# A change to a kernel

A Trainium2 kernel in raw Bass. Each change is traced through the code before it is run; then its result is given, and at the end why.

## The inputs

From the reference program:

~~~python
D_MODEL = 1024
BATCH = 1
SEQ = 256
DEPTH = 2
DN_HEAD_DIM = 128
DN_HEADS = D_MODEL // (2 * DN_HEAD_DIM)
DN_WIDTH = DN_HEADS * DN_HEAD_DIM
DN_CONV = 5
DN_CHUNK = 64
HG_EXPAND = 128
HG_HEAD_DIM = 128
HG_HEADS = D_MODEL // (2 * HG_HEAD_DIM)
HG_KEY_WIDTH = HG_HEADS * HG_EXPAND
HG_VAL_WIDTH = HG_HEADS * HG_HEAD_DIM
HG_CHUNK = 32
D_FF = 2816
FFN_CONV = 3
EPS = 1e-6
IN_SIZES = (3 * DN_WIDTH, DN_WIDTH, 2 * DN_HEADS, 2 * DN_HEADS,
            HG_KEY_WIDTH, HG_KEY_WIDTH, HG_KEY_WIDTH, HG_VAL_WIDTH, HG_VAL_WIDTH,
            D_MODEL, D_MODEL)
IN_COLS = 4 * DN_WIDTH + 4 * DN_HEADS + 3 * HG_KEY_WIDTH + 2 * HG_VAL_WIDTH + 2 * D_MODEL
HEAD_DIM = 64
N_HEADS = D_MODEL // HEAD_DIM
A_KV_HEADS = 4
CMP_BLOCK = 32
CMP_STRIDE = 16
CMP_HIDDEN = 256
SEL_BLOCK = 64
N_SELECT = 16
WINDOW_A = 512
QUERY_BLOCK = 128
B_KV_HEADS = 2
WINDOW_B = 128
N_A_LAYERS = max(1, DEPTH // 2)
CONV_WIDTH = 3
ROPE_THETA = 10000.0
NEG = -1e30
FORCE = 1e6
def setup_inputs(seed=0):
    out = dict(first_inputs(seed))
    for name, value in second_inputs(seed + 1).items():
        if name != "x":
            out[name + "_2"] = value
    return out
def setup_inputs(seed=0):
    import zlib
    import numpy as np
    out = dict(_drawn_inputs(seed))
    spreads = {}
    factors = {'dn_norm': 4.406,
     'hg_norm': 4.816,
     'ffn_conv_bias': 3.147,
     'norm_attn_2': 6.011,
     'norm_ffn_2': 2.77,
     'kv_norm_2': 8.0,
     'b_sinks_2': 9.368,
     'ffn_conv_b_2': 2.82,
     'final_norm_2': 8.061}
    for name, (base, spread) in spreads.items():
        noise = np.random.default_rng([zlib.crc32(name.encode()), seed]).standard_normal(out[name].shape)
        drawn = base * np.exp(spread * noise) if base else spread * noise
        out[name] = jnp.asarray(drawn.astype(out[name].dtype))
    for name, factor in factors.items():
        out[name] = (out[name] * factor).astype(out[name].dtype)
    return out
~~~

## The kernel

This version passes the check below. Parts that the changes do not touch are left out, as marked.

~~~python
import numpy as np
from contextlib import ExitStack
import concourse.bass as bass
from concourse import mybir
F = mybir.dt.float32
R = mybir.dt.float32r
U8 = mybir.dt.uint8
ALU = mybir.AluOpType
ACT = mybir.ActivationFunctionType
AX = mybir.AxisListType.X
NEG = -1e30
EPS = 1e-6
NRAW = 3
NWS = 3
DFF_T = 22
def par_layout():
    at, n = {}, 0
    for name, w in [("mix_norm", 16), ("ffn_norm", 16), ("final_norm", 8), ("norm_attn_2", 16),
# ... lines 19 to 22 left out
        at[name] = n
        n += w
    return at, n
# ... lines 26 to 37 left out
    def up(self, *key, of=None):
        self.n += self.by
        if key:
            self.value[key] = self.n
        if of is not None:
            of.append((self.h, self.n))
        return self.h, self.by
# ... lines 45 to 60 left out
    def give(self, *key):
        self.free.append((self.bank[key], key))
# ... lines 63 to 70 left out
        self.e, self.seen = e, {}
    def wait_ge(self, h, v):
        if v > self.seen.get(id(h), 0):
            self.seen[id(h)] = v
            self.e.wait_ge(h, v)
# ... lines 76 to 80 left out
class Half:
    def __init__(self, tile, at):
        self.tile, self.at = tile, at
    def __getitem__(self, key):
        rows, cols = key
        k, o = divmod(cols.start, 256)
        at = k * 512 + self.at + o
        return self.tile[rows, at:at + cols.stop - cols.start]
def program(nc, a):
    P_AT, P_W = par_layout()
    ctx = ExitStack()
    with ctx:
# ... lines 93 to 98 left out
        WH, WL = sb("WH", NWS * 2048, R), sb("WL", NWS * 2048, R)
# ... lines 100 to 112 left out
        with nc.sbuf_tensor("SB", [128, 13312], F) as SB:
# ... lines 114 to 117 left out
        with nc.sbuf_tensor("SA", [128, 11280], F) as SA:
# ... lines 119 to 122 left out
        ps = Banks([ctx.enter_context(nc.psum_tensor(f"PS{i}", [128, 512], F)) for i in range(8)])
        P, A, V, G = (line(f"s_{name}_done") for name in ("pe_group", "act", "dve", "pool"))
# ... lines 125 to 147 left out
        NORM = {"m0": ("mix_norm", 0), "m1": ("mix_norm", 8), "f0": ("ffn_norm", 0), "f1": ("ffn_norm", 8),
                "g0": ("norm_ffn_2", 0), "g1": ("norm_ffn_2", 8), "sk": ("kv_norm_2", 0), "s": ("norm_attn_2", 8)}
        def norm_gain(st, k):
            if st == "n":
                return WFN[:, k:k + 1]
            name, at = NORM[st]
            return par(name, at + k)
# ... lines 155 to 198 left out
        def raw(i):
            return RAW[:, slot[i] * 2048:slot[i] * 2048 + plan[i][1]]
        def half(W, i):
            s = (i % NWS) * 2048
            return W[:, s:s + plan[i][1]]
# ... lines 204 to 206 left out
        it, hq = SA[:, 3072:4096], SA[:, 4096:5120]
# ... lines 208 to 274 left out
        Q = SA[:, 0:2048]
        KK, VB = SA[:, 2048:4096], SA[:, 6144:7168]
        RAWQ = SB[:, 4096:6144]
        SN = [SB[:, 12800:13312], SA[:, 8960:9472]]
        TN = [SA[:, 10496:11008], SA[:, 8192:8704]]
# ... lines 280 to 315 left out
        def tensor(e):
            w = Waits(e)
            use = iter(range(len(plan)))
# ... lines 319 to 327 left out
            def chunk():
                i = next(use)
                if i > 2:
                    w.wait_ge(*A["w hi", i])
                    w.wait_ge(*V["w lo", i])
                return i, half(WH, i), half(WL, i)
# ... lines 334 to 336 left out
            def feat(key, nk=8, st=None, width=256, xh=XH, xl=XL, xo=0, ready=x_halves, opens=None, at=6, begun=None, first=0):
                i, wh, wl = chunk() if begun is None else begun
                for g in range(0, width // 128, 2):
                    p = bank(*key, g // 2) if begun is None else ps[(*key, g // 2)]
                    for k in range(first, nk):
                        if k == at and opens is not None:
# ... lines 343 to 356 left out
            def block(key, at, k, st, xh, xl):
                i, wh, wl = at
# ... lines 359 to 409 left out
            def turned(key, width, buf, copied):
# ... lines 411 to 440 left out
            def mixer(l):
# ... lines 442 to 447 left out
                for c in range(6):
                    feat((st, "qkv", c), st=st, opens=st if c == 1 else None, at=3 if l else 6)
# ... lines 450 to 460 left out
                turned((st, "abT"), 16, abT, V["ab", st])
# ... lines 462 to 593 left out
                def half_chunk(key, half):
                    if half == 0:
                        open_[key] = (*chunk(), bank(*key))
                    i, wh, wl, p = open_[key]
                    for k in range(4 * half, 4 * half + 4):
# ... lines 599 to 605 left out
                    if half == 1:
# ... lines 607 to 609 left out
                def zproj(c, half):
                    half_chunk((st, "zp", c, 0), half)
                def gate(c, half):
                    half_chunk((st, "gate", c, 0), half)
# ... lines 614 to 623 left out
                def w_solve(d, j, rhs):
# ... lines 625 to 628 left out
                    w.wait_ge(*G["zeros", st])
# ... lines 630 to 794 left out
            def nsa():
# ... lines 796 to 832 left out
                turned((st, "glT"), 48, glT, V["gl", st])
# ... lines 834 to 858 left out
                def cmp_scores():
                    p = bank(st, "cs")
                    w.wait_ge(*V["KC"])
                    w.wait_ge(*V["rope q", st, 3])
                    for j in range(2):
                        for i in range(8):
                            c = (j * 8 + i) * 32
                            last = mm(p[:, c:c + 32], Q[:, i * 256 + j * 128:i * 256 + j * 128 + 128],
# ... lines 867 to 882 left out
                def scores(u):
                    t_, j = divmod(u, 2)
                    wd, g = 128 * (j + 1), t_ // 2
                    w.wait_ge(*V["rope q", st, t_ // 2])
                    for n in range(2):
                        w.wait_ge(*V["rope k", st, n])
                        w.wait_ge(*A["rope k", st, n])
                    for r in range(2):
                        o = v3(ps[st, "sc", u, r][:, 0:2 * wd], 2)
                        mm(o, Q[64 * r:64 * r + 64, t_ * 256 + j * 128:t_ * 256 + j * 128 + 128], unit_keys(g, r, wd), False, True) \
# ... lines 893 to 897 left out
                    for i in range(j + 1):
                        p = bank(st, "tu", u, i)
                        for c in range(4):
                            last = tr(p[:, c * 128:c * 128 + 128], pb[:, i * 512 + c * 128:i * 512 + c * 128 + 128])
                        last.then_inc(*P.up("ps", st, "tu", u, i))
                    for i in range(j + 1):
                        ps.give(st, "tu", u, i)
                def compressed(t_, first):
                    p = bank(st, "av", t_) if first else ps[st, "av", t_]
                    w.wait_ge(*V["VCp"])
                    w.wait_ge(*A["PcT"])
                    return mm(p[:, 0:256], VCp[:, t_ * 128:t_ * 128 + 128], PcT[:, t_ // 4 * 256:t_ // 4 * 256 + 256], first, not first)
                def av(u):
                    t_, j = divmod(u, 2)
                    g, pt = t_ // 2, PTn[j]
                    p = bank(st, "av", t_) if u == 0 else ps[st, "av", t_]
                    w.wait_ge(*A["v", 0])
                    w.wait_ge(*A["v", 1])
                    w.wait_ge(*A["pt", st, u])
                    for x in range(2):
                        for k in range(j + 1):
                            for r in range(2):
                                c = ((2 * r + x) * (j + 1) + k) * 128
                                last = mm(p[64 * r:64 * r + 64, j * 128:j * 128 + 128], v_block(x * 8 + k * 4 + g), pt[:, c:c + 128],
                                          (u, x, k) == (0, 0, 0), t_ > 0 and j == 1)
                    if u == 1:
                        last = compressed(0, False)
                    last.then_inc(*P.up("ps", st, "av", u))
                    if j:
                        ps.give(st, "av", t_)
                masked(0)
                for u in range(16 + 3):
                    if u < 16:
                        scores(u)
                        if u == 0:
                            q_chunk(3)
                        if 1 <= u < 3:
                            tokm((st, "v", u - 1), st)
                            ps.give(st, "v", u - 1)
                        if u == 1:
                            cmp_scores()
                    if 0 <= u - 2 < 16:
                        turn(u - 2)
                    if u == 3:
                        cmp_turn()
                    if u < 16:
                        for r in range(2):
                            ps.give(st, "sc", u, r)
                        if u == 2:
                            ps.give(st, "cs")
                    if u >= 5 and u % 2:
                        compressed((u - 3) // 2, True)
                    if u + 1 < 16:
                        masked(u + 1)
                    if u >= 3:
                        av(u - 3)
                project("no", "no", "g0", XH2, XL2)
            def swa():
                st = "s"
                feat((st, "kv"), st="sk", xh=XH2, xl=XL2)
                ps.give(st, "kv", 0)
                def heads_kv():
                    w.wait_ge(*A["kv"])
                    p = bank(st, "kvT")
                    for j in range(2):
                        last = tr(p[:, j * 128:j * 128 + 128], kv[:, 256 + j * 128:384 + j * 128])
                    last.then_inc(*P.up("ps", st, "kvT"))
# ... lines 965 to 971 stand in the diff
                q_chunk(1)
                q_chunk(2)
                P.note("fs", st)
                def masked(t_):
                    for r in range(2):
                        p = bank(st, "sc", t_, r)
# ... lines 978 to 984 stand in the diff
                    for j in range(2):
                        for r in range(2):
                            p, h = ps[st, "sc", t_, r], slice(64 * r, 64 * r + 64)
                            last = mm(p[:, 128 * j:128 + 256 * j], Q[h, t_ * 256 + j * 128:t_ * 256 + j * 128 + 128],
                                      KK[h, g * 256:g * 256 + 128 + 128 * j], False, j == 1)
                            if j:
                                last.then_inc(*P.up("ps", st, "sc", t_, r))
                def turn(t_):
                    pb = PBu[t_ % 3]
                    w.wait_ge(*V["weighed", st, t_])
                    for r in range(2):
                        p = bank(st, "tu", t_, r)
                        for c in range(3):
                            last = tr(p[:, c * 128:c * 128 + 128], pb[:, r * 384 + c * 128:r * 384 + c * 128 + 128])
                        last.then_inc(*P.up("ps", st, "tu", t_, r))
                    for r in range(2):
                        ps.give(st, "tu", t_, r)
                def av(t_):
                    p, g = bank(st, "av", t_), t_ // 4
                    w.wait_ge(*A["vs"])
                    w.wait_ge(*A["pt", st, t_])
                    pts = [PTu[t_ % 2][:, r * 384:r * 384 + 384] for r in range(2)]
                    for r, pt in enumerate(pts):
                        mm(p[64 * r:64 * r + 64, 0:256], v_block(g), pt[:, 0:256], True, False)
                    for r, pt in enumerate(pts):
                        last = mm(p[64 * r:64 * r + 64, 128:256], v_block(2 + g), pt[:, 256:384], False, True)
                    last.then_inc(*P.up("ps", st, "av", t_))
                    ps.give(st, "av", t_)
                masked(0)
                begun = None
                for t_ in range(8 + 3):
                    if t_ < 8:
                        scores(t_)
                        if t_ == 0:
                            q_chunk(3)
                    if t_ == 8:
                        begun = chunk()
                        bank("so", "out", 0, 0)
                    if t_ >= 8:
                        for k in (2 * t_ - 16, 2 * t_ - 15):
                            block(("so", "out", 0), begun, k, "so", XH2, XL2)
                    if 0 <= t_ - 2 < 8:
                        turn(t_ - 2)
# ... lines 1028 to 1033 stand in the diff
                        av(t_ - 3)
                project("so", "so", "g1", XH2, XL2, begun=begun, first=6)
            p = bank("warm")
            w.wait_ge(*V["ones"])
            for _ in range(10):
                mm(p[:, 0:128], ones, ones, True, True)
            ps.give("warm")
            P.note("sq", "m0")
            P.note("f0", "m0")
            for l in range(2):
                mixer(l)
                ffn(f"f{l}", "m1" if l == 0 else "n")
            nsa()
            ffn("g0", "s")
            swa()
            ffn("g1", "fin2")
        def scalar(e):
            w = Waits(e)
            at = {"use": 0, "split": 0}
            def act(out, x, f, *key, bias=0.0, scale=1.0, of=None):
                e.activation(out, x, f, bias=bias, scale=scale).then_inc(*A.up(*key, of=of))
            def cp(out, x, *key, of=None):
                e.copy(out, x).then_inc(*A.up(*key, of=of))
            def tables(name):
                e.preload_act_table_set(name)
            def waits(*pairs):
                for s in pairs:
                    w.wait_ge(*s)
            def split_to(c):
                while at["split"] <= min(c, len(plan) - 1):
                    i = at["split"]
                    at["split"] += 1
                    w.wait_ge(*s_raw[slot[i]]["raw", i])
                    if slot_before(i) is not None:
                        w.wait_ge(*P["w", slot_before(i)])
                    cp(half(WH, i), raw(i), "w hi", i)
            def chunk():
                at["use"] += 1
                split_to(at["use"] + NWS - 1)
            def square(st, n, added):
                waits(added, *fence("sq", st))
                act(SQ[n], X[:, 512 * n:512 * n + 512], ACT.Square, "sq", st, n)
            def rms(st):
                waits(P["ps", "sq", st], V["eps"], V["nw", st])
                act(rs, ps["sq", st][:, 0:256], ACT.Ln, "ln", st, bias=eps, scale=1.0 / 1024, of=ps.out("sq", st))
                w.wait_ge(*A["ln", st])
                act(rs, rs, ACT.Exp, "rs", st, scale=-0.5)
            def upper(st, n, added, free):
                waits(added, *free)
                for k in (2 * n, 2 * n + 1):
                    s = slice(k * 256, k * 256 + 256)
                    e.mul(halves_of(st)[0][:, s], X[:, s], norm_gain(st, k)).then_inc(*A.up("x hi", st, k))
            def project(st, nxt, free):
                A.note("sq", nxt)
                for c in range(4):
                    upper(nxt, c, V["x", st, c], free)
                    square(nxt, c, V["x", st, c])
                    chunk()
                A.note("nw", nxt)
                A.note("f0", nxt)
            def mixer(l):
                st = f"m{l}"
                f0 = fence("f0", st)
                def finish(c):
                    waits(V["conv", st, c], *f0)
                    act(qkv[c], CV[c % 2], ACT.Silu, "qkv", st, c)
                    if c < 4:
# ... lines 1101 to 1443 left out
            def low_sum(out, bank, *free):
                for j in range(2):
                    waits(P[("ps", *bank, j)], *free)
                    cp(out[:, j * 256:j * 256 + 256], ps[(*bank, j)][:, 256:512], "low sum", *bank, j, of=ps.out(*bank, j))
# ... lines 1448 to 1514 left out
            def turned_halves(st, name, i, width=512):
                w.wait_ge(*V[name + " in", st, i])
                if name == "q":
                    waits(*([V["rope q", st, i - 2]] if i > 1 else [V["rope k", st, 0 if st == "s" else i]]))
                for j in range(4):
                    cp(TN[i % 2][QUART[j], 0:width], SN[i % 2][QUART[j ^ 1], 0:width], name + " turned", st, i)
            def nsa():
# ... lines 1522 to 1534 left out
                def both_halves(n):
                    w.wait_ge(*V["rope k", st, n])
                    for h in range(2):
                        cp(KKv[HALF[1 - h], h:4:2, n], KKv[HALF[h], h:4:2, n], "rope k", st, n)
# ... lines 1539 to 1585 left out
                def av(u):
                    t_ = u // 2
                    if u % 2:
                        w.wait_ge(*P["ps", st, "av", u])
                        cp(XH2[:, t_ * 256:t_ * 256 + 256], ps[st, "av", t_][:, 0:256], "o hi", st, t_, of=ps.out(st, "av", t_))
                        A.note("x hi", "no", t_)
                for u in range(16 + 3):
                    if u == 1:
                        turned_halves(st, "q", 3)
                    if 1 <= u < 3:
                        soft(u)
                    if u == 1:
                        chunk()
                    if u == 2:
                        w.wait_ge(*V["pc in"])
                        o = PC.rearrange("p (h n) -> p h n", n=16)[:, :, 0:15]
                        act(o, o, ACT.Exp, "pc exp")
                    if 1 <= u < 3:
                        values(u - 1)
                    if 0 <= u - 2 < 16:
                        turn(u - 2)
                    if u == 0 or 3 <= u < 16:
                        soft(u)
                    if u == 3:
                        w.wait_ge(*P["ps", st, "pct"])
                        cp(PcT, ps[st, "pct"][:, :], "PcT", of=ps.out(st, "pct"))
                    if u >= 3:
                        av(u - 3)
                tables("natural_log_exp_and_others")
                project("no", "g0", fs)
            def swa():
                st = "s"
                f0 = fence("f0", st)
                chunk()
                waits(P["ps", st, "kv", 0], *f0)
                cp(kv, ps[st, "kv", 0][:, :], "kv", of=ps.out(st, "kv", 0))
                rms(st)
                def heads_kv():
                    waits(P["ps", st, "kvT"], V["rsT", st])
                    for j in range(2):
                        e.mul(VB[:, j * 128:j * 128 + 128], ps[st, "kvT"][:, j * 128:j * 128 + 128], rsT[:, j:j + 1]) \
                            .then_inc(*A.up("vs", of=ps.out(st, "kvT")))
                chunk()
                turned_halves(st, "k", 0, 256)
                heads_kv()
                tables("exp_and_others")
                w.wait_ge(*V["rope k", st, 0])
                for h in range(2):
                    cp(KK[HALF[1 - h], h * 256:h * 256 + 256], KK[HALF[h], h * 256:h * 256 + 256], "rope k", st, 0)
                turned_halves(st, "q", 0)
                chunk()
                turned_halves(st, "q", 1)
                A.note("fs", st)
                fs = fence("fs", st)
                def soft(t_):
                    s, pb = sts[t_ % 3], PBu[t_ % 3]
                    waits(*fs)
                    if t_ > 2:
                        w.wait_ge(*P["ps", st, "tu", t_ - 3, 1])
                    w.wait_ge(*V["max", st, t_])
                    for r in range(2):
                        for j, (lo, hi) in enumerate(((0, 128), (128, 384))):
                            i = 2 * r + j
                            e.activation(pb[:, r * 384 + lo:r * 384 + hi], ps[st, "sc", t_, r][:, lo:hi], ACT.Exp, bias=s[:, i:i + 1],
                                         accum_out=s[:, 4 + i:5 + i]).then_inc(*A.up("soft", st, t_, of=ps.out(st, "sc", t_, r)))
                    w.wait_ge(*V["sink in", st, t_])
                    act(s[:, 8:12], s[:, 8:12], ACT.Exp, "sink", st, t_)
# ... lines 1653 to 1659 stand in the diff
                def av(t_):
                    w.wait_ge(*P["ps", st, "av", t_])
                    cp(XH2[:, t_ * 256:t_ * 256 + 256], ps[st, "av", t_][:, 0:256], "o hi", st, t_, of=ps.out(st, "av", t_))
                    A.note("x hi", "so", t_)
                chunk()
                for t_ in range(8 + 3):
                    if 0 <= t_ - 2 < 8:
                        turn(t_ - 2)
                    if t_ < 8:
                        soft(t_)
                    if t_ == 8:
                        chunk()
                    if t_ >= 3:
                        av(t_ - 3)
                tables("natural_log_exp_and_others")
                project("so", "g1", fs)
            tables("natural_log_exp_and_others")
            w.wait_ge(*s_gain["gain"])
            A.note("sq", "m0")
            for n in range(4):
                upper("m0", n, s_x[n]["x"], [])
                s = slice(n * 512, n * 512 + 512)
                w.wait_ge(*s_first[n]["raw"])
                cp(half(WH, 0)[:, s], raw(0)[:, s], "w hi first", 0, n)
                if n == 3:
                    A.note("w hi", 0)
                if n in (1, 2):
                    square("m0", n - 1, s_x[n - 1]["x"])
            def quarters(i):
                w.wait_ge(*s_raw[slot[i]]["raw", i])
                for n in range(4):
                    s = slice(n * 512, n * 512 + 512)
                    cp(half(WH, i)[:, s], raw(i)[:, s], "w hi first", i, n)
                A.note("w hi", i)
            quarters(1)
            square("m0", 2, s_x[2]["x"])
            square("m0", 3, s_x[3]["x"])
            quarters(2)
            at["split"] = 3
            w.wait_ge(*s_par["par"])
            A.note("nw", "m0")
            A.note("f0", "m0")
            for l in range(2):
                mixer(l)
                ffn1(l)
            nsa()
            ffn2(0)
            swa()
            ffn2(1)
            rms("fin2")
        def vector(e):
            w = Waits(e)
            at = {"use": 0, "split": 0}
            def tt(out, x, y, op, *key, of=None):
                e.tensor_tensor(out, x, y, op).then_inc(*V.up(*key, of=of))
            def ts(out, x, s1, s2, op0, op1, *key, of=None):
                if op1 is None:
                    e.tensor_scalar(out, x, s1, None, op0).then_inc(*V.up(*key, of=of))
                else:
                    e.tensor_scalar(out, x, s1, s2, op0, op1).then_inc(*V.up(*key, of=of))
            def stt(out, x, s, y, op0, op1, *key, of=None):
                e.scalar_tensor_tensor(out=out, in0=x, scalar=s, in1=y, op0=op0, op1=op1).then_inc(*V.up(*key, of=of))
            def cp(out, x, *key, of=None):
                e.tensor_copy(out, x).then_inc(*V.up(*key, of=of))
            def waits(*pairs):
                for s in pairs:
                    w.wait_ge(*s)
            def low(out, x, hi, *key, of=None):
                tt(out, x, hi.bitcast(F), ALU.subtract, *key, of=of)
            def split_to(c):
                while at["split"] <= min(c, len(plan) - 1):
                    i = at["split"]
                    at["split"] += 1
                    w.wait_ge(*A["w hi", i])
                    low(half(WL, i), raw(i), half(WH, i), "w lo", i)
            def chunk(n=1):
                for _ in range(n):
                    at["use"] += 1
                    split_to(at["use"] + NWS - 2)
            def lower(st, n):
                xh, xl = halves_of(st)
                for k in (2 * n, 2 * n + 1):
                    s = slice(k * 256, k * 256 + 256)
                    w.wait_ge(*A["x hi", st, k])
                    stt(xl[:, s], X[:, s], norm_gain(st, k), xh[:, s].bitcast(F), ALU.mult, ALU.subtract, "x lo", st, k)
# ... lines 1745 to 1771 left out
            def scaled_both(out, bank, *key):
                for j in range(2):
                    o = out[:, j * 256:j * 256 + 256]
                    w.wait_ge(*A[("low sum", *bank, j)])
# ... lines 1776 to 1782 left out
            def lower_bounds():
# ... lines 1784 to 1788 left out
                for j in range(2):
                    tt(ex[:, 8 * j:8 * j + 8], lb[:, 8 * j:8 * j + 8], m, ALU.subtract, "lb in")
# ... lines 1791 to 1799 left out
                tt(LB[:, 0:8], ex[:, 0:8], ex[:, 0:8], ALU.subtract)
                w.wait_ge(*V["lb cum"])
                tt(LB[:, 8:16], x[:, 32:40], ex[:, 0:8], ALU.subtract, "lb raw")
                w.wait_ge(*V["lb raw"])
# ... lines 1804 to 1813 left out
            def mixer(l):
# ... lines 1815 to 1856 left out
                def f_log(c):
                    E_, L1, L2 = HT[c % 2]
                    w.wait_ge(*A["f l2", st, c])
                    tt(L2, L2, L1, ALU.subtract, "f log", st, c)
# ... lines 1861 to 1867 left out
                def k_out(c):
# ... lines 1869 to 1871 left out
                    for j in range(2):
                        i = 2 * c + j
                        ops = (ALU.add, ALU.subtract) if d else (ALU.subtract, ALU.add)
# ... lines 1875 to 1917 left out
                tt(bg, lb_, gc, ALU.subtract, "bg", st)
# ... lines 1919 to 1924 left out
                def dm_in(h, d):
                    c = 4 * d + h
                    p, dm = ps[st, "row", h, d], Dm[c % 2 + 2 * d]
                    minor, ms, at, m1 = (slice(0, 128), slice(128, 256), 1, "MF") if d == 0 else \
                        (slice(256, 384), slice(0, 128), 0, "MB")
                    waits(P["ps", st, "row", h, d], V["gc", st], V["k", st, 1], *([V["pair", st, h - 2, d]] if h > 1 else []))
                    stt(dm[:, minor], p[:, ms], gc[:, at, c:c + 1], cn(m1), ALU.subtract, ALU.min, "dm", st, h, d,
# ... lines 1932 to 1971 left out
                def z_in(n):
# ... lines 1973 to 1988 left out
                    tt(zv[:, :, :, 0:hf], refl, left[:, :, :, 0:hf], ALU.subtract)
                    tt(zv[:, :, :, hf:B], right[:, :, :, hf:B], refr, ALU.subtract, "z in", st, n)
# ... lines 1991 to 2021 left out
                def lower_y(c):
                    s = slice(c * 512, c * 512 + 512)
                    w.wait_ge(*A["y hi", st, c])
                    low(INL[:, s], O[:, s], INH[:, s], "y lo", st, c)
# ... lines 2026 to 2121 left out
                for c in range(2):
# ... lines 2123 to 2137 left out
                    for n in range(2):
# ... lines 2139 to 2141 left out
                        low(INL[:, sm], MG[n], INH[:, sm], "mg lo", st, c, n)
# ... lines 2143 to 2145 left out
            def down(st, nxt):
                V.note("sq", nxt)
                V.note("nw", nxt)
                def added_halves(f):
                    x, key = X[:, f * 256:f * 256 + 256], (st, "down", f)
                    w.wait_ge(*P["ps", *key])
                    tt(x, x, ps[key][:, 0:256], ALU.add, "x half", st, f, of=ps.out(*key))
                    w.wait_ge(*V["x half", st, f])
# ... lines 2154 to 2200 left out
            def ffn1(l):
# ... lines 2202 to 2207 left out
                def lower_in(c):
                    s = slice(c * 512, c * 512 + 512)
                    w.wait_ge(*A["in hi", st, c])
                    low(INL[:, s], F1[c % 3][:, 512:1024], INH[:, s], "in lo", st, c)
# ... lines 2212 to 2232 left out
            def ffn2(l):
# ... lines 2234 to 2239 left out
                def lower_in(c):
                    s = slice(c * 512, c * 512 + 512)
                    w.wait_ge(*A["in hi", st, c])
                    low(INL[:, s], F2[c % 3][:, 1024:1536], INH[:, s], "in lo", st, c)
# ... lines 2244 to 2271 left out
            def rope_in(st, name, i, x, out, cos, sin, of):
                if name == "q":
                    waits(*([A["q turned", st, i - 2], V["rope q", st, i - 2]] if i > 1 else
                            [A["k turned", st, 0 if st == "s" else i]] if i == 0 or st == "n" else []))
# ... lines 2276 to 2279 left out
            def q_in(st, c):
                waits(P["ps", st, "q", c, 0], V["angles", st])
                rope_in(st, "q", c, ps[st, "q", c, 0][:, :], RAWQ[:, c * 512:c * 512 + 512], COSq, SINq, ps.out(st, "q", c, 0))
            def q_out(st, c):
                s = slice(c * 512, c * 512 + 512)
                waits(G["q turned", st, c] if st == "s" and c > 1 else A["q turned", st, c], V["q in", st, c])
                tt(Q[:, s], RAWQ[:, s], TN[c % 2], ALU.subtract, "rope q", st, c)
# ... lines 2287 to 2292 left out
            def nsa():
# ... lines 2294 to 2300 left out
                scaled(kc_raw, (st, "kc", 0), "kc raw")
                scaled(vc_raw, (st, "vc", 0), "vc raw")
                chunk()
                def cmp_in(n):
                    w.wait_ge(*V[("kc raw", "vc raw")[n]])
# ... lines 2306 to 2319 left out
                def k_out(n):
                    waits(A["k turned", st, n], V["k in", st, n])
                    for h in range(2):
                        tt(KKv[HALF[h], h:4:2, n], v3(KU[n], 2)[HALF[h]], v3(TN[n], 2)[HALF[h]], ALU.subtract, "rope k", st, n)
# ... lines 2324 to 2344 left out
                w.wait_ge(*G["hid 0"])
# ... lines 2346 to 2353 left out
                q_out(st, 0)
# ... lines 2355 to 2363 left out
                q_out(st, 1)
# ... lines 2365 to 2371 left out
                waits(V["kc rot"], G["KC 0"])
# ... lines 2373 to 2376 left out
                q_out(st, 2)
                V.note("fs", st)
                fs = fence("fs", st)
                def cmp_soft(part):
# ... lines 2381 to 2384 left out
                    if part == 0:
# ... lines 2386 to 2391 left out
                        tt(o, o, st1.unsqueeze(2).to_broadcast([128, 32, 15]), ALU.subtract, "pc in")
# ... lines 2393 to 2422 left out
                def av(u):
                    t_ = u // 2
                    if u % 2:
                        s = slice(t_ * 256, t_ * 256 + 256)
                        w.wait_ge(*A["o hi", st, t_])
                        low(XL2[:, s], ps[st, "av", t_][:, 0:256], XH2[:, s], "o lo", st, t_, of=ps.out(st, "av", t_))
                        V.note("x lo", "no", t_)
                for u in range(16 + 3):
                    if u < 16:
                        tops(u)
                    if u == 0:
                        q_in(st, 3)
                    if u == 1:
                        q_out(st, 3)
                    if 1 <= u < 3:
                        chunk()
                    if u == 2:
                        cmp_soft(0)
                    if 0 <= u - 1 < 16:
                        weigh(u - 1)
                    if u == 2:
                        cmp_soft(1)
                    if u >= 3:
                        av(u - 3)
                project("no", "g0")
            def swa():
                st = "s"
                chunk()
                angles(st)
                ts(nsink, par("sinks", 0, 16), -1.0, None, ALU.mult, None, "nsink")
                waits(V["angles", st], A["kv"])
                rope_in(st, "k", 0, kv[:, 0:256], KU[0][:, 0:256], COSr, SINr, None)
                turn_rs(st, 1.0)
                chunk()
                waits(A["k turned", st, 0], V["k in", st, 0])
                for h in range(2):
                    tt(KK[HALF[h], h * 256:h * 256 + 256], KU[0][HALF[h], 0:256], TN[0][HALF[h], 0:256], ALU.subtract, "rope k", st, 0)
                q_in(st, 0)
                chunk()
                q_in(st, 1)
                q_out(st, 0)
                chunk()
                q_in(st, 2)
                q_out(st, 1)
                V.note("fs", st)
                fs = fence("fs", st)
                def tops(t_):
                    s = sts[t_ % 3]
                    if t_ > 2:
                        w.wait_ge(*V["weighed", st, t_ - 3])
                    for r in range(2):
                        p = ps[st, "sc", t_, r]
                        waits(P["ps", st, "sc", t_, r], *fs)
                        e.tensor_reduce(s[:, 2 * r:2 * r + 1], p[:, 0:128], AX, ALU.max, negate=True) \
                            .then_inc(*V.up(of=ps.out(st, "sc", t_, r)))
                        e.tensor_reduce(s[:, 2 * r + 1:2 * r + 2], p[:, 128:384], AX, ALU.max, negate=True) \
                            .then_inc(*V.up("top", st, t_, r, of=ps.out(st, "sc", t_, r)))
                    waits(V["top", st, t_, 1], V["nsink"])
                    c = nsink[:, 2 * t_:2 * t_ + 2].unsqueeze(2).to_broadcast([128, 2, 2])
                    tt(v3(s[:, 0:4], 2), v3(s[:, 0:4], 2), c, ALU.min, "max", st, t_)
                    w.wait_ge(*V["max", st, t_])
                    tt(v3(s[:, 8:12], 2), v3(s[:, 0:4], 2), c, ALU.subtract, "sink in", st, t_)
                def weigh(t_):
                    s, pb = sts[t_ % 3], PBu[t_ % 3]
                    waits(A["soft", st, t_], A["sink", st, t_])
                    tt(s[:, 4:8], s[:, 4:8], s[:, 8:12], ALU.add, "sum", st, t_)
                    w.wait_ge(*V["sum", st, t_])
                    e.reciprocal(s[:, 12:16], s[:, 4:8]).then_inc(*V.up("inv", st, t_))
                    w.wait_ge(*V["inv", st, t_])
                    for r in range(2):
                        for j, (lo, hi) in enumerate(((0, 128), (128, 384))):
                            o = pb[:, r * 384 + lo:r * 384 + hi]
                            ts(o, o, s[:, 12 + 2 * r + j:13 + 2 * r + j], None, ALU.mult, None, "weighed", st, t_)
                def av(t_):
                    s = slice(t_ * 256, t_ * 256 + 256)
# ... lines 2498 to 2517 stand in the diff
            e.memset(ones, 1.0).then_inc(*V.up("ones"))
            e.memset(eps, EPS).then_inc(*V.up("eps"))
            w.wait_ge(*s_gain["gain"])
            V.note("sq", "m0")
            for n in range(4):
                w.wait_ge(*s_x[n]["x"])
                lower("m0", n)
                s = slice(n * 512, n * 512 + 512)
                w.wait_ge(*A["w hi first", 0, n])
                low(half(WL, 0)[:, s], raw(0)[:, s], half(WH, 0)[:, s], "w lo first", 0, n)
                if n == 3:
                    V.note("w lo", 0)
                    squares("m0", 1)
            def quarters(i):
                for n in range(4):
                    s = slice(n * 512, n * 512 + 512)
                    w.wait_ge(*A["w hi first", i, n])
                    low(half(WL, i)[:, s], raw(i)[:, s], half(WH, i)[:, s], "w lo first", i, n)
                V.note("w lo", i)
            quarters(1)
            squares("m0", 2)
            squares("m0", 3)
            quarters(2)
            at["split"] = 3
            w.wait_ge(*s_par["par"])
            tt(WFN, par("final_norm", 0, 8), par("norm_attn_2", 0, 8), ALU.mult, "wfn")
            V.note("nw", "m0")
            V.note("f0", "m0")
            mixer(0)
            ffn1(0)
            mixer(1)
            ffn1(1)
            nsa()
            ffn2(0)
            swa()
            ffn2(1)
            for n, (lo, hi) in enumerate(last_parts):
                waits(A["rs", "fin2"], A["xg", hi - 1])
                o, x = (t[:, lo * 256:hi * 256].rearrange("p (b t) -> p b t", t=256) for t in (dst, XG))
                tt(o, x, rs.unsqueeze(1).to_broadcast([128, hi - lo, 256]), ALU.mult, "out", n)
        def sync(e):
            w = Waits(e)
            def load(i):
                j = slot_former[i]
                for l in range(2):
                    if j == z_after[l]:
                        w.wait_ge(*V["outputs", f"m{l}"])
                if j is not None:
                    w.wait_ge(*A["w hi", j])
                    w.wait_ge(*V["w lo", j])
                e.dma_start(raw(i), plan[i][0]).then_inc(*s_raw[slot[i]].up("raw", i))
            e.dma_start(PR[:, 0:16], a["par"][:, 0:16]).then_inc(*s_gain.up("gain"))
            for n in range(4):
                s = slice(512 * n, 512 * n + 512)
                e.dma_start(X[:, s], a["xt"][:, s]).then_inc(*s_x[n].up("x"))
                e.dma_start(raw(0)[:, s], plan[0][0][:, s]).then_inc(*s_first[n].up("raw"))
            load(1)
            load(2)
            e.dma_start(PR[:, 16:P_W], a["par"][:, 16:P_W]).then_inc(*s_par.up("par"))
            load(3)
            e.dma_start(C[:, :], a["cn"]).then_inc(*s_cn.up("cn"))
            e.dma_start(SB[:, 4096:6912], a["mk"]).then_inc(*s_mk.up("mk"))
            for i in range(4, len(plan)):
                if i == FIRST_CMP_LOAD:
                    e.dma_start(PE2[:, 0:32], a["pe2"]).then_inc(*s_pe2.up("pe2"))
                    for s in fence("f0", "f1"):
                        w.wait_ge(*s)
                    e.dma_start(CW[0], a["cmp_w1"][0]).then_inc(*s_cw[0].up("cw"))
                if i == CMP_LOADS:
                    for s in fence("f0", "n"):
                        w.wait_ge(*s)
                    e.dma_start(CW[2], a["cmp_w1"][2]).then_inc(*s_cw[2].up("cw"))
                    e.dma_start(CW[1], a["cmp_w1"][1]).then_inc(*s_cw[1].up("cw"))
                if i == CMP_LOADS + 1:
                    e.dma_start(CW[3], a["cmp_w1"][3]).then_inc(*s_cw[3].up("cw"))
                    e.dma_start(W2, a["cmp_w2"]).then_inc(*s_w2.up("w2"))
                    e.dma_start(MV, a["mv"]).then_inc(*s_mv.up("mv"))
                load(i)
            for n, (lo, hi) in enumerate(last_parts):
                w.wait_ge(*V["out", n])
                e.dma_start(a["out"][:, lo * 256:hi * 256], dst[:, lo * 256:hi * 256]).then_inc(*s_out.up("out"))
            w.wait_ge(*s_out["out"])
        def gpsimd(e):
            w = Waits(e)
            def zeros(out, *key):
                e.memset(out, 0.0).then_inc(*G.up(*key))
                w.wait_ge(*G[key])
            for st in ("m0", "m1"):
                for d in (1, 0):
                    w.wait_ge(*(P["ps", st, "row", 3, 1] if d else P["ps", st, "y6"]))
                    zeros(XTF[d][HALF[1 - d], :, HALF[d]], "zeros", st)
            for s in (*fence("f0", "n"), P["ps", "sq", "n"]):
                w.wait_ge(*s)
            zeros(SB[:, 10240:10496], "hid 0")
            zeros(KC, "KC 0")
            for i in (2, 3):
                w.wait_ge(*V["q in", "s", i])
# ... lines 2615 to 2620 stand in the diff
        ps.restart()
        for s in lines:
            s.restart()
        block = ctx.enter_context(nc.Block())
        @block.sync
        def _(e):
            sync(e)
        @block.tensor
        def _(e):
            tensor(e)
        @block.scalar
        def _(e):
            scalar(e)
        @block.vector
        def _(e):
            vector(e)
        @block.gpsimd
        def _(e):
            gpsimd(e)
def constants():
    p = np.arange(128)
    f = np.float32
    s, t = p[:, None], p[None, :]
    cn = np.zeros((128, CN_W), f)
    def put(name, m):
        cn[:, CN[name]:CN[name] + 128] = m
    put("ident", s == t)
    put("TU", s <= t)
    put("TL", s >= t)
    put("MF", np.where(s <= t, 0, NEG))
    put("I64", s % 64 == t)
    put("MB", np.where(s >= t, 0, NEG))
    swap = (p // 64) * 64 + (p % 64 + 32) % 64
    rot = (s == swap[None, :]).astype(f)
    put("ROT", rot)
    inv = f(10000.0) ** (-np.arange(32, dtype=f) / f(32))
    sign = np.where(p % 64 < 32, -1.0, 1.0).astype(f)
    def rope(pos):
        ang = (pos.astype(f)[None, :] * inv[p % 32][:, None]).astype(f)
        return np.cos(ang).astype(f), (np.sin(ang) * sign[:, None]).astype(f)
    cn[:, CN_COS:CN_COS + 256], cn[:, CN_SIN:CN_SIN + 256] = rope(np.arange(256))
    end = np.arange(15) * 16 + 31
    cn[:, CN_CC:CN_CC + 15], cn[:, CN_CS:CN_CS + 15] = rope(end)
    for j in range(2):
        ok = end[None, :] <= (128 * j + p)[:, None]
        cn[:, CN_CM + 16 * j:CN_CM + 16 * j + 15] = np.where(ok, -NEG, NEG)
        cn[:, CN_CV + 16 * j:CN_CV + 16 * j + 15] = ok
    mk = np.zeros((128, 3, 7, 128), f)
    for lv in range(7):
        b = 2 << lv
        same = s // b == t // b
        sr, tr = s % b >= b // 2, t % b >= b // 2
        mk[:, 0, lv] = same & sr & ~tr
        mk[:, 1, lv] = same & ~sr & tr
        mk[:, 2, lv] = same & (sr != tr)
    r, c = np.arange(128)[:, None], np.arange(512)[None, :]
    for kind in range(3):
        for b in range(2):
            mk[64 * b:64 * b + 64, kind, :, 0:64] = mk[64 * b:64 * b + 64, kind, :, 64 * b:64 * b + 64]
    mv = (r // 16 == 2 * (c // 128) + c % 128 // 64) & (r % 16 < 15)
    mk = np.concatenate([mk.reshape(128, -1), np.where(t > s, 0, NEG).astype(f)], axis=1)
    return cn, mk, np.ascontiguousarray(mv.astype(f))
def chunks(w, nk, width):
    K, N = w.shape
    x = w.reshape(K // (128 * nk), nk, 128, N // width, width).transpose(0, 3, 2, 1, 4)
    return np.ascontiguousarray(x).reshape(-1, 128, nk * width)
def halves_in_turn(w):
# ... lines 2688 to 2742 left out
~~~

## The check

Each version is built for the chip and then run in the instruction-level simulator with its race detector on. The run must end, and the outputs must be finite and agree with the reference within bounds. A version can fail by a data race, a semaphore race, a deadlock, NaN or inf, wrong values, a read of memory that it has not written, or a refusal by the build. The simulator fills memory that was never written with NaN and refuses most reads of bytes that still belong to an earlier tile.

## Change 1, to the kernel above

~~~diff
--- before.py
+++ after.py
@@ -965,7 +965,8 @@
                     ps.give(st, "kvT")
                 def q_chunk(c):
                     feat((st, "q", c), st=st, opens=None if c else st)
-                    ps.give(st, "q", c, 0)
+                    if c < 3:
+                        ps.give(st, "q", c, 0)
                 q_chunk(0)
                 rs_turned(st)
                 heads_kv()
@@ -978,7 +979,7 @@
                         mm(p[:, 128:256], id16, mp16, True, False)
                         mm(v3(p[:, 0:512], 2)[:, :, 0:128], id16, mb16.unsqueeze(1).to_broadcast([128, 2, 128]), False, False)
                 def scores(t_):
-                    w.wait_ge(*V["rope q", st, t_ // 2])
+                    w.wait_ge(*(G if t_ > 3 else V)["rope q", st, t_ // 2])
                     w.wait_ge(*V["rope k", st, 0])
                     w.wait_ge(*A["rope k", st, 0])
                     g = t_ // 4
@@ -1028,6 +1029,8 @@
                     if t_ < 8:
                         for r in range(2):
                             ps.give(st, "sc", t_, r)
+                        if t_ == 0:
+                            ps.give(st, "q", 3, 0)
                     if t_ < 7:
                         masked(t_ + 1)
                     if t_ >= 3:
@@ -1653,7 +1656,7 @@
                 def turn(t_):
                     if t_ > 1:
                         w.wait_ge(*P["ps", st, "av", t_ - 2])
-                    w.wait_ge(*V["rope q", st, 2])
+                    w.wait_ge(*G["rope q", st, 2])
                     for r in range(2):
                         w.wait_ge(*P["ps", st, "tu", t_, r])
                         cp(PTu[t_ % 2][:, 384 * r:384 * r + 384], ps[st, "tu", t_, r][:, 0:384], "pt", st, t_, of=ps.out(st, "tu", t_, r))
@@ -2498,20 +2501,28 @@
                     w.wait_ge(*A["o hi", st, t_])
                     low(XL2[:, s], ps[st, "av", t_][:, 0:256], XH2[:, s], "o lo", st, t_, of=ps.out(st, "av", t_))
                     V.note("x lo", "so", t_)
+                at["use"] += 1
+                lo_i = at["split"]
+                at["split"] += 1
+                def low_quarter(n):
+                    s = slice(n * 512, n * 512 + 512)
+                    w.wait_ge(*A["w hi", lo_i])
+                    low(half(WL, lo_i)[:, s], raw(lo_i)[:, s], half(WH, lo_i)[:, s], "w lo", lo_i)
                 for t_ in range(8 + 3):
                     if t_ == 2:
                         weigh(1)
                     if t_ < 8:
                         tops(t_)
                     if t_ == 0:
-                        chunk()
+                        low_quarter(0)
+                        low_quarter(1)
                         weigh(0)
                     if t_ == 1:
                         q_in(st, 3)
                     if 3 <= t_ < 9:
                         weigh(t_ - 1)
-                    if t_ in (2, 4):
-                        q_out(st, t_ // 2 + 1)
+                    if 5 <= t_ < 7:
+                        low_quarter(t_ - 3)
                     if t_ >= 3:
                         av(t_ - 3)
                 project("so", "g1")
@@ -2615,6 +2626,9 @@
                 w.wait_ge(*V["rope q", "s", i - 2])
                 for j in range(4):
                     e.tensor_copy(TN[i % 2][QUART[j], 0:512], SN[i % 2][QUART[j ^ 1], 0:512]).then_inc(*G.up("q turned", "s", i))
+                w.wait_ge(*G["q turned", "s", i])
+                s = slice(i * 512, i * 512 + 512)
+                e.tensor_tensor(Q[:, s], RAWQ[:, s], TN[i % 2], ALU.subtract).then_inc(*G.up("rope q", "s", i))
         for count in (tensor, scalar, vector, gpsimd, sync):
             count(Blank())
         ps.dry = False
~~~

### Trace

1. Hunks in order.
- Tensor `q_chunk`: the PSUM bank of ("s","q",3,0) is no longer given at once.
- Tensor `scores`: for t_ > 3 the wait on "rope q" moves from V to G (chunks 2, 3 of `Q`).
- Tensor loop: `ps.give(st, "q", 3, 0)` comes at t_ == 0, after the two "sc" banks.
- Scalar `turn`: the wait on "rope q" 2 moves from V to G; it guards the copy into `PTu`.
- Vector `swa`: `chunk()` at t_ == 0 becomes four `low_quarter` calls on `WL` (t_ = 0, 0, 5, 6), and `q_out(st, 2)`, `q_out(st, 3)` are removed.
- GpSimd: after the four copies into `TN[i % 2]`, a wait on "q turned" and a subtract into `Q[:, s]` from `RAWQ` and `TN`, keyed G "rope q" i, for i = 2, 3.

2. Keys. Does any wait still name V["rope q","s",2] or 3? GpSimd waits `V["rope q", "s", i - 2]`, so 0 and 1, which `q_out(st, 0)` and `q_out(st, 1)` still write. Vector `rope_in` for i = 2, 3 waits `A["q turned", st, i - 2]` and `V["rope q", st, i - 2]`, again 0 and 1. Scalar `turned_halves` runs for "q" only with i = 0, 1 in `swa` and waits on "rope k". Tensor `scores`: t_ = 0..3 give t_ // 2 = 0, 0, 1, 1 on V; t_ = 4..7 give 2, 2, 3, 3 on G. Every named key has a writer.

3. The new GpSimd subtract, operands. `Q = SA[:, 0:2048]`, `RAWQ = SB[:, 4096:6144]`, `TN` in `SA`: all SBUF, all fp32, [128, 512], starting at partition 0. The Trainium skill, "GPSIMD Engine Reference", gives the engine a two-input `tensor_tensor` on SBUF and bars only PSUM. i = 2 writes `Q[:, 1024:1536]` from `RAWQ[:, 1024:1536]` and `TN[0]`; i = 3 writes `Q[:, 1536:2048]` from `TN[1]`. This is the formula of `q_out`. Does PE read `Q` as float32r, which would tie the writer's dtype? `SA` is declared `F` and `Q` is a plain slice of it; the body of `mm` is left out.

4. Its reads. The same page warns that consecutive Pool instructions are no barrier between cores. The added `w.wait_ge(*G["q turned", "s", i])` holds the value of the fourth copy, since `up` overwrites the key each time, so all four quadrant copies have completed. `RAWQ` chunk i comes from `rope_in` in `q_in(st, i)`; GpSimd waits `V["q in", "s", i]`. The removed `q_out` waited for exactly `G["q turned", st, c]` and `V["q in", st, c]`, and both waits now stand on GpSimd.

5. Its write. Who used `SA[:, 1024:2048]` before, and is GpSimd ordered after them? Earlier readers are in `nsa` and in whatever "g0" aliases there. GpSimd waits on V "q in" i, and `q_in` waits `P["ps", st, "q", c, 0]`, a PE group issued after all `nsa` and "g0" matmuls; V's counter reaching "q in" also covers V's earlier instructions. `V["rope q", "s", i - 2]` follows `A["q turned", st, c]`, an ACT instruction in `swa`, which covers ACT's earlier work. For i = 3 the copies write `TN[1]` while the i = 2 subtract reads `TN[0]` and writes another slice of `Q`: disjoint bytes.

6. Later users of the same bytes. `PTu`'s placement is left out; scalar `turn` waits on "rope q" 2 before writing it, and now on G, where `TN[0]` and `RAWQ` chunk 2 are last read. Are `SN[1]`, `TN[1]` and `RAWQ` chunk 3 free before "g1" reuses them? PE `scores(6)` waits `G["rope q", st, 3]`; V `tops(6)` waits on `P["ps", st, "sc", 6, r]` and ACT `soft(6)` on `V["max", st, 6]`, so all three engines are ordered after the last GpSimd read from trip 6 on. Before the change, V ran `q_out(st, 3)` at trip 4. The only V work between is `tops(5)`, `weigh`, `av` and quarter 2, on `sts`, `PBu`, `XL2`, `WL`, which were already live in trips 0 to 4 while `TN[1]` was pending. ACT had no earlier wait that names chunk 3.

7. The split chunk, counters. Old `chunk()` did `use += 1` and `split_to(use + 1)`, one chunk per call in steady state, so split = use + 2 afterwards. The new code adds one to each and keeps that relation. Let "kv" be plan index k. V calls `chunk()` three times in `swa` (after kv, q0, q1); after the first, use = k+1 and chunk k+2 is split, then k+3, k+4. So lo_i = k+5. The plan order is kv, q0..q3 = k..k+4, and k+5 is the first "so out" chunk, taken by PE at `begun = chunk()` at t_ == 8. Quarters n = 0, 1, 2, 3 cover columns 0:2048, the slot width; eight k blocks of 256 columns fill 2048. `V["w lo", lo_i]` ends at the fourth quarter's value, so PE and sync `load` wait for all four.

8. The `WL` slot. (k+5) % 3 equals (k+2) % 3, the slot of q1. Can a quarter overwrite it under PE's reads? Each quarter waits `A["w hi", lo_i]`, and ACT's `split_to` waits `P["w", slot_before(i)]` before that copy. ACT's calls reach k+3, k+4, k+5, k+6, so k+5 is copied before ACT's loop, and V's wait at trip 0 is met without V's loop.

9. Deadlock from the late "w lo". PE needs it at t_ == 8; V gives it at trip 6 after `tops(6)` and `weigh(5)`, needing PE `scores(6)` and ACT `soft(5)`, both before trip 8. Sync `load(i)` with `slot_former[i]` = k+5 is delayed until trip 6. With three raw slots that is k+8. ACT's `chunk()` at t_ == 8 asks for k+7, and k+8 only in `project`. Lines 155 to 198, which fix `slot` and `slot_former`, are left out.

10. Deadlock through GpSimd. ACT `turn(0)` at trip 2 waits G "rope q" 2, which needs V "q in" 2 and "rope q" 0, both before V's loop. PE `scores(6)` needs V `q_in(st, 3)` at trip 1, which needs PE `q_chunk(3)` at trip 0. None of these waits on a later step.

11. The bank give. `give` appends to `ps.free`; the q3 bank now follows sc(0,0) and sc(0,1). `masked(1)` and later `bank` calls come after all three gives, so the number free at each call is unchanged and only the order differs. The q3 bank is read by V at trip 1 after `tops(1)`; had `masked(1)` taken it, PE would wait on a reader that waits on `scores(1)`. The later place in the list makes that less likely than before. `Banks.bank` is left out. Readers register through `ps.out`, untouched here.

12. Semaphores. G is incremented by GpSimd alone, one per instruction, and the "q turned" wait separates the copies from the subtract. V gains four increments in place of three removed; the dry pass recomputes all values.

13. Weighing. No fault follows from the printed lines. The riskiest new access is the GpSimd subtract reading `TN[i % 2]` across cores and writing `Q`; `w.wait_ge(*G["q turned", "s", i])` closes the read, and the G waits in `scores` and `turn` close its consumers. The forecast is a pass.

Verdict before the run: it passes the check (chance of passing: 80 in 100).

### Result

The version failed with a data race.

~~~text
RaceCondition: Serialization hazard (Pool instruction with Q7 core 2 reading SBUF partitions 32-47 then Pool instruction with Q7 core 0 reading SBUF partitions 32-47): the earlier instruction is Pool instruction #16 and engine Pool is only synchronized with Pool instructions through #14 when the current instruction issues; two Q7 cores both reading, or both writing, the same 16 SBUF partitions at the same time can corrupt data and hang the Pool engine (seen on trn2 hardware). Make the Pool engine wait for the earlier instruction's completion before it issues the current one.
Earlier instruction:
I-18345 :  PL TensorTensor wait:S[s_pool_done]>=10 out=[dt.float32@SA_set+1024:[[11280, 128], [1, 512]]] in=[dt.float32@SB_set+5120:[[13312, 128], [1, 512]], dt.float32@SA_set+10496:[[11280, 128], [1, 512]]] op=AluOpType.subtract  update:S[s_pool_done]++1
Current instruction:
I-18347 :  PL TensorCopy wait:S[s_dve_done]>=1443 out=[dt.float32@SA_set+8192:[[11280, 32], [1, 512]]] in=[dt.float32@SA_set+369920:[[11280, 32], [1, 512]]]  update:S[s_pool_done]++1
~~~

## Trying a fix

The message names two Pool instructions. The earlier reads `RAWQ` chunk 2 (`SB` 4096 + 1024) and `TN[0]` (`SA` 10496): the added subtract for i = 2. The current one is the first copy for i = 3. Its input offset 369920 is 32 * 11280 + 8960, so it reads `SN[1]` on partitions 32-63 and writes `TN[1]` at `SA` 8192. The subtract starts at partition 0, so core 2 reads partitions 32-47; the copy starts at 32, so core 0 reads them. Its `s_dve_done` wait leaves the subtract open. The trace's step 5 compared only bytes. The change added the subtract without a wait behind it. The repair must complete each subtract before the next copies; a wait on its own key does that, as `zeros` does. The other full-height Pool step, `KC`, already has one.

~~~diff
--- before.py
+++ after.py
@@ -2630,4 +2630,5 @@
                 s = slice(i * 512, i * 512 + 512)
                 e.tensor_tensor(Q[:, s], RAWQ[:, s], TN[i % 2], ALU.subtract).then_inc(*G.up("rope q", "s", i))
+                w.wait_ge(*G["rope q", "s", i])
         for count in (tensor, scalar, vector, gpsimd, sync):
             count(Blank())
~~~

The i = 3 copies now issue only after the i = 2 subtract completes, so cores 0 and 2 cannot share partitions 32-47. The four copies all use cores 0 and 1, on separate quadrants. The wait names an increment already issued by Pool, whose inputs depend on no later Pool step, so it adds no deadlock and changes no count. What remains is a second fault hidden behind this one, in the late `WL` quarters or left-out placements; that is the smaller likelihood. Chance of passing: 85 in 100.

The patched version passed the check.

The run confirms that a completion wait after the subtract ends the reported race; the patched version was not run on a chip. The patch cures the fault, keeps the whole change and gives up the subtract's overlap with the next copies. The wait after i = 3 orders no later Pool step. "The other full-height Pool step, `KC`" miscounts: `zeros(SB[:, 10240:10496], "hid 0")` also spans all partitions, and the height of `KC` is a guess at left-out lines. The claim that the four copies use cores 0 and 1 on separate quadrants rests on `QUART`, whose definition is left out; the message prints only one of these copies, with 32 partitions.

## Why change 1 failed

The deciding rule comes from the message: two Q7 cores must not both read, or both write, the same 16 partitions at once, even on disjoint bytes. The passing kernel had only copies in this loop, each with the same core-to-partition pairing on both trips. The message says that this overlap can corrupt data and hang the Pool engine, as seen on trn2 hardware, so the failing version is at risk on a chip too (not run there).

The trace in hindsight. Step 5 reached the pair and dismissed it with "disjoint bytes". The bytes are disjoint, but the step assumed that this makes two unordered Pool instructions safe. It looked only at the copies' writes, not at their reads of `SN[i % 2][QUART[j ^ 1], 0:512]`.

Step 4 cited the warning about Q7 cores and applied it only to the copies before the subtract. Step 12's "the "q turned" wait separates the copies from the subtract" holds within one trip only. Step 13 named the right instruction but closed only its read of the copies' output and its consumers on other engines, so its "No fault follows from the printed lines" was wrong.

Step 7 also miscounts, without bearing on this failure. Vector `swa` calls `chunk()` four times before its loop, not three: the last one stands just before `q_in(st, 2)`. By the step's own formula `lo_i` is then k+6, the second "so out" chunk, in the slot of q2. Steps 8 and 9 carry the same slip: ACT's calls still reach k+6 before its loop, and PE takes k+5, not `lo_i`, at t_ == 8, so the quarters are needed later than step 9 says.

To carry over. When a compute instruction is added to a GpSimd stream, map core to partitions read and written, counted from each operand's start partition, for it and for every instruction that it may overlap, across the loop's next trip too. Where two different cores both read, or both write, the same 16 partitions, look for a wait on the earlier instruction's completion even if the bytes are disjoint.
